# A change to a kernel

A Trainium2 kernel in raw Bass. Each change is traced through the code before it is run; then its result is given, and at the end why.

## The inputs

From the reference program:

~~~python
D_MODEL = 1024
BATCH = 1
SEQ = 512
DEPTH = 1
N_HEADS = 16
HEAD_DIM = 64
N_KV = 4
GROUP = N_HEADS // N_KV
ROPE_DIM = HEAD_DIM // 4
ROPE_THETA = 500000.0
CMP_BLOCK = 32
CMP_STRIDE = 16
CMP_HIDDEN = 4 * HEAD_DIM
SEL_BLOCK = 64
SEL_TOPK = 16
WINDOW = 512
Q_BLOCK = 128
CONV_DIM = D_MODEL
CONV_WIDTH = 31
D_FF = ((8 * D_MODEL // 3 + 255) // 256) * 256
EPS = 1e-6
SPLIT_SIZES = [N_HEADS * HEAD_DIM] + [N_KV * HEAD_DIM] * 6 + [3 * N_HEADS, CONV_DIM, CONV_DIM, D_MODEL, D_MODEL]
IN_COLS = sum(SPLIT_SIZES)
_first_inputs = first_inputs
_narrow_inputs = first_inputs
POOL_WINDOWS = (2, 4, 8, 16)
N_POOL_GROUPS = 4
POOL_WIDTH = D_MODEL // 2
POOL_GROUP = POOL_WIDTH // N_POOL_GROUPS
POOL_OUT_GROUP = D_MODEL // N_POOL_GROUPS
DN_HEADS = 8
DN_HEAD_DIM = 128
DN_WIDTH = DN_HEADS * DN_HEAD_DIM
CONV_K = 4
CHUNK = 64
D_FF_2 = 4 * D_MODEL
PLE_DIM = 256
LN_EPS = 1e-5
RMS_EPS = 1e-6
L2_EPS = 1e-6
DEEPNORM_ALPHA = (2.0 * DEPTH) ** 0.25
QKV_WIDTH = 3 * DN_WIDTH
def setup_inputs(seed=0):
    out = dict(first_inputs(seed))
    for name, value in second_inputs(seed + 1).items():
        if name != "x":
            out[name + "_2"] = value
    for name, value in third_inputs(seed + 2).items():
        if name != "x":
            out[name + "_3"] = value
    return out
def setup_inputs(seed=0):
    import zlib
    import numpy as np
    out = dict(_drawn_inputs(seed))
    spreads = {}
    factors = {'g_mix_3': 2.69, 'g_pe_3': 19.821, 'sinks_3': 4.763, 'rel_bias_3': 4.497}
    for name, (base, spread) in spreads.items():
        noise = np.random.default_rng([zlib.crc32(name.encode()), seed]).standard_normal(out[name].shape)
        drawn = base * np.exp(spread * noise) if base else spread * noise
        out[name] = __import__('jax').numpy.asarray(drawn.astype(out[name].dtype))
    for name, factor in factors.items():
        out[name] = (out[name] * factor).astype(out[name].dtype)
    return out
~~~

## The kernel

This version passes the check below. Parts that the changes do not touch are left out, as marked.

~~~python
import math
from contextlib import ExitStack
import numpy as np
import concourse.bass as bass
from concourse import mybir
F32 = mybir.dt.float32
F32R = mybir.dt.float32r
I32 = mybir.dt.int32
ALU = mybir.AluOpType
ACT = mybir.ActivationFunctionType
AX = mybir.AxisListType
P = 128
S = 512
# ... lines 14 to 25 left out
PLANS = {
    1: [("conv_gate", 16), ("qk", 16), ("token_major", 5), ("compress", 4), ("attn_gate", 8), ("conv_merge_gate", 8), ("conv_out", 8),
# ... lines 28 to 35 left out
    first, count, n = {}, {}, 0
# ... lines 37 to 54 left out
CONSTS = {
    1: places(("ident", 128), ("ones", 128), ("swap", 128), ("causal", 128), ("cmp_mask", 4 * NCMP), ("cmp_valid", 4),
# ... lines 57 to 64 left out
def constants():
# ... lines 66 to 75 left out
    put(1, "swap", ((m % DH < 8) & (k == m + 8)) | ((m % DH >= 8) & (m % DH < 16) & (k == m - 8)))
# ... lines 77 to 85 left out
    first = (m % 2 == 1) & (k == m - 1)
# ... lines 87 to 99 left out
def build(nc, t, out, blocks=(1, 2, 3)):
    ctx = ExitStack()
    FIRST, COUNT, LAST, n_units = plan(blocks)
    with ctx:
# ... lines 104 to 121 left out
        big = sb("big", [P, BIG])
# ... lines 123 to 245 left out
        mm_done = sem("mm_done")
        act_read, dve_read = sem("act_read"), sem("dve_read")
# ... lines 248 to 253 left out
        rope_table, swapped, roped = sem("rope_table"), sem("swapped"), sem("roped")
# ... lines 255 to 279 left out
        gate_scaled, proj_done, proj_kept = sem("gate_scaled"), sem("proj_done"), sem("proj_kept")
# ... lines 281 to 304 left out
        def _(sp):
# ... lines 306 to 309 left out
            with sp.Fori(1, n_units // 2) as i:
# ... lines 311 to 315 left out
        def _(pool):
# ... lines 317 to 322 left out
            def low_halves(a, b):
                with pool.Fori(a // 2, b // 2) as i:
# ... lines 325 to 382 left out
        def _(a):
# ... lines 384 to 408 left out
            def rstd(to=1, dst=None):
                a.wait_ge(var_ready, c.add("var"))
                link(a.activation(stat[:, 0], stat[:, 0], ACT.Ln))
                a.activation(stat[:, to] if dst is None else dst, stat[:, 0], ACT.Exp, scale=-0.5).then_inc(rstd_ready, 1)
# ... lines 413 to 419 left out
            def norm_out(gain, bias, dst, extra=None, between=lambda k: None):
                base = c["x_normed"]
                for k in range(KT):
                    a.wait_ge(x_scaled, base + k + 1)
                    if extra is None:
                        a.activation(HI[dst][:, k], X[:, k], ACT.Identity, bias=bias(k), scale=gain(k)).then_inc(hi_made, 1)
                    a.activation(X[:, k], X[:, k], ACT.Identity, bias=bias(k), scale=gain(k)).then_inc(x_normed, 1)
                    if extra is not None:
# ... lines 428 to 444 left out
            def loop(name, epilogue=None, begun=False):
                first, n = FIRST[name], COUNT[name]
                def two(i, begun=False):
                    for u in range(2):
                        s = (first + u) % 2
                        if u or not begun:
                            split_hi(first + 2 * i + u + 1, 1 - s)
                        if epilogue:
                            epilogue(i, u, first + 2 * i + u, s)
                if first == 0 or begun:
                    two(0, begun)
                with a.Fori(1 if first == 0 or begun else 0, n // 2) as i:
                    two(i)
# ... lines 458 to 491 left out
            def token_major(name, n, dst, func=lambda k: ACT.Copy, between=lambda k: None, copied=True, whole=False):
                base = c["tok"]
                for k in range(n + 1):
                    if k < n:
                        U = FIRST[name] + k
                        (pass_hi if whole and k == n - 1 else split_hi)(U + 1, (U + 1) % 2)
                        between(k)
                    if k < n and copied:
                        a.wait_ge(mm_done, U + 1)
                        if k >= 2:
                            a.wait_ge(tok_tr, base + k - 1)
                        a.activation(stat[:, k % 2], bank[U % 2][:], func(k)).then_inc(act_read, 1)
                    if k >= 1:
                        a.wait_ge(tok_tr, base + k)
                        for to, which in dst(k - 1):
                            ins = a.copy(to, bank[6 + (k - 1) % 2].rearrange("p (q n) -> p q n", q=TT)[:, :, which])
                        ins.then_inc(tok_kept, 1)
                c.add("read", n if copied else 0)
                c.add("tok", n)
# ... lines 511 to 518 left out
            def scaled_gate(func):
                base = c["gate_scaled"]
                def epilogue(i, u, U, s):
                    if u == 0:
                        a.wait_ge(gate_scaled, base + i + 1)
                        a.activation(tmp[:, 2], tmp[:, 2], func).then_inc(act_read, 1)
                return epilogue
            def embedding_gates(b):
                base, scaled = c["added"], c["gate_scaled"]
                tables(SIGMOID)
                for n in range(COUNT[f"ple_{b}"]):
# ... lines 530 to 543 left out
                    else:
                        a.wait_ge(gate_scaled, scaled + k + 1)
# ... lines 546 to 560 left out
            def gated(name, func, begun=False, scaled=False):
                tables(SIGMOID if func == ACT.Sigmoid else SILU)
                loop(name, (scaled_gate if scaled else gate)(func), begun)
                c.add("gate_scaled", COUNT[name] // 2 if scaled else 0)
                c.add("read", COUNT[name] // 2)
                c.add("dve_read", COUNT[name] // 2)
            def block_1():
# ... lines 568 to 620 left out
                token_major("token_major", 5, lambda k: [(V_TOK[:, k], slice(0, P))],
# ... lines 622 to 744 left out
            def block_2():
# ... lines 746 to 755 left out
                token_major("beta_a", 1, lambda k: [(BA, slice(0, 16))])
# ... lines 757 to 946 left out
            def block_3():
# ... lines 948 to 979 left out
                token_major("v_3", 5, lambda k: [(VP[:, 2 * k + h, :, halves[h]], halves[h]) for h in range(2)] if k < 4 else
# ... lines 981 to 1058 left out
        def _(v):
# ... lines 1060 to 1152 left out
            def residual_add_shifted(name, factor, between):
                first, used = FIRST[name], c["dve_read"]
                for k in range(KT):
                    if k == 1:
                        v.wait_ge(pivot_made, c.add("pivot"))
# ... lines 1158 to 1169 left out
            def residual_add_final(name):
# ... lines 1171 to 1190 left out
                for k in range(KT):
                    if k == 1:
                        v.wait_ge(pivot_made, c.add("pivot"))
# ... lines 1194 to 1214 left out
            def residual_add(name, factor=None):
                first = FIRST[name]
                with v.Fori(0, COUNT[name] // 2) as i:
                    for u in range(2):
# ... lines 1219 to 1221 left out
                        (v.tensor_tensor(x, x, o, ALU.add) if factor is None else
                         v.scalar_tensor_tensor(x, x, factor, o, ALU.mult, ALU.add)).then_inc(dve_read, 1)
                c.add("dve_read", 8)
            def residual_add_norm(name, factor=None, mean=False, between=lambda k: None):
                first, used = FIRST[name], c["dve_read"]
                for k in range(KT):
                    v.wait_ge(mm_done, first + k + 1)
                    x, o = X[:, k], bank[(first + k) % 2][:]
                    (v.tensor_tensor(x, x, o, ALU.add) if factor is None else
# ... lines 1231 to 1254 left out
            def scaled_operands(name, dst):
                first, n = FIRST[name], COUNT[name] // 2
                reads, used, made = c["act_read"], c["dve_read"], c["made"]
                with v.Fori(0, n) as i:
                    v.wait_ge(mm_done, first + 2 * i + 1)
                    v.tensor_tensor(tmp[:, 2], bank[first % 2][:], stat[:, 1], ALU.mult).then_inc(gate_scaled, 1)
# ... lines 1261 to 1276 left out
            def block_1():
# ... lines 1278 to 1473 left out
                with v.Fori(0, 4) as i:
# ... lines 1475 to 1505 left out
            def squared_relu(name, dst, scaled=False):
# ... lines 1507 to 1509 left out
                with v.Fori(0, 4) as i:
# ... lines 1511 to 1535 left out
            def block_2():
# ... lines 1537 to 1720 left out
                with v.Fori(0, 4) as i:
# ... lines 1722 to 1761 left out
            def embed(b):
# ... lines 1763 to 1765 left out
                for k in range(KT):
                    gate = tmp[:, 2 + k % 2]
                    if b == 3:
                        U = first + 1 + k + k // 5
                        v.wait_ge(mm_done, U + 1)
                        v.tensor_tensor(gate, bank[U % 2][:], stat[:, 0], ALU.mult).then_inc(gate_scaled, 1)
                    if b == 2 and k == 1:
                        v.wait_ge(pivot_made, c.add("pivot"))
# ... lines 1774 to 1907 left out
                    v.tensor_tensor(tmp[:, n % 2], tmp[:, n % 2], tmp[:, 2 + n % 2], ALU.add).then_inc(full_made, 1)
                    v.wait_ge(full_made, full + n + 1)
                    v.tensor_copy(HI[A][:, n], tmp[:, n % 2]).then_inc(hi_made, 1)
                    v.wait_ge(hi_made, made + n + 1)
                    v.tensor_tensor(LO[A][:, n], tmp[:, n % 2], HI[A][:, n].bitcast(F32), ALU.subtract).then_inc(lo_made, 1)
                c.add("made", 8)
                c.add("full", 8)
                c.add("dve_read", 8)
                residual_add_operand("w_o_3", 3, "g_mlp", B)
                variance()
                for q in range(4):
                    squared_relu(f"up_{q}_3", A, True)
                    if q == 0:
                        v.wait_ge(p_in, 32)
                        for k in range(2):
                            to_operand(P3[:, k], E, k)
                    if q < 3:
                        residual_add(f"down_{q}_3")
                residual_add_operand("down_3_3", 3, "g_pe", B)
                variance()
                embed(3)
                variance()
                for k in range(KT):
                    v.scalar_tensor_tensor(X[:, k], X[:, k], col(3, "g_final", k), stat[:, 1], ALU.mult, ALU.mult).then_inc(x_normed, 1)
            for b in blocks:
                {1: block_1, 2: block_2, 3: block_3}[b]()
        @block.tensor
        def _(pe):
            c = Count()
            def three(o, l_hi, l_lo, r_hi, r_lo, start, stop):
                pe.matmul(o, l_hi, r_hi, start=start, stop=False)
                pe.matmul(o, l_hi, r_lo, start=False, stop=False)
                return pe.matmul(o, l_lo, r_hi, start=False, stop=stop)
            def sum_squares():
                pe.wait_ge(sq_added, c.add("sq_added", KT - 1))
                pe.matmul(bank[7][:], ones, stat[:, 1], start=True, stop=True).then_inc(sq_summed, 1)
            def mean():
                pe.wait_ge(x_summed, c.add("x_summed", KT - 1))
                pe.matmul(bank[6][:], ones, stat[:, 0], start=True, stop=True).then_inc(mean_ready, 1)
            def unit(U, s, dst, nk=KT, made=None, before_last=None, to=None):
                pe.wait_ge(w_lo_ready, U + 1)
                for k in range(nk):
                    if before_last and k == nk - 1:
                        before_last()
                    if made is not None:
                        pe.wait_ge(lo_made, made + k + 1)
# ... lines 1954 to 1983 stand in the diff
                    unit(first + 2 * i + 1, (first + 1) % 2, dst)
# ... lines 1985 to 1990 stand in the diff
                    for u, k in ((0, n), (1, n - behind)):
                        s = (first + u) % 2
                        if k == 0:
                            pe.wait_ge(w_lo_ready, first + u + 1)
                        if 0 <= k < KT:
                            if u == 0:
                                pe.wait_ge(lo_made, c["made"] + k + 1)
                            ins = three(bank[s][:], w_hi[:, s, k], w_lo[:, s, k], HI[dst][:, k], LO[dst][:, k], k == 0, k == KT - 1)
                            if k == KT - 1:
                                ins.then_inc(mm_done, 1)
                c.add("made", KT)
            def pivot(ready, value, src):
                def begin():
                    pe.wait_ge(ready, value)
                    pe.matmul(bank[6][:], ones, src, start=True, stop=True).then_inc(pivot_made, 1)
                return begin
# ... lines 2007 to 2028 stand in the diff
                first = FIRST[name]
                abase, dbase = c["act_read"], c["dve_read"]
                banks_free()
                def two(i):
                    pe.wait_ge(act_read, abase + i)
                    unit(first + 2 * i, first % 2, even, made=c["made"] if fresh == even else None)
                    pe.wait_ge(dve_read, dbase + i)
                    unit(first + 2 * i + 1, (first + 1) % 2, odd, made=c["made"] if fresh == odd != even else None)
                if first == 0:
                    pair_fresh(name, even)
                with pe.Fori(1 if first == 0 else 0, COUNT[name] // 2) as i:
                    two(i)
                c.add("act_read", COUNT[name] // 2)
# ... lines 2042 to 2053 stand in the diff
                        pe.wait_ge(reader, c[key] + k)
                        if tok + k > 2:
                            pe.wait_ge(tok_kept, tok + k - 2)
                        for q in range(TT):
                            ins = pe.transpose(bank[6 + (k - 1) % 2][:, q * P:q * P + P], stat[:, (k - 1) % 2, q * P:q * P + P], ident)
# ... lines 2059 to 2064 stand in the diff
                pairs("conv_gate")
                pe.wait_ge(params_in, c.add("params", 16 * 5))
                def swap(k):
                    if k >= 2:
# ... lines 2069 to 2082 stand in the diff
                        ins = pe.transpose(bank[2 + m][:, mt * 124:(mt + 1) * 124], HID_T[:, m, mt * P:mt * P + P], ident[0:124, 0:124])
                    ins.then_inc(cmp_sum, 1)
                def one_chunk(m, n, w):
                    if n % 8 == 0:
                        pe.wait_ge(blocks_made, 2 * m + n // 8 + 1)
                    return pe.matmul(bank[6 + m][0:124, 0:256], BLOCKS[:, m, n].rearrange("p g n -> p (g n)"), w,
                                     start=n == 0, stop=n == 15)
                def values_part(k):
                    U = FIRST["compress"] + k
                    pe.wait_ge(w_loaded[U % 2], (U - U % 2) * 8 + 16)
                    for n in range(4):
                        ins = one_chunk(1, 4 * k + n, raw[:, U % 2, 256 * n:256 * n + 256])
                    ins.then_inc(mm_done, 1)
                pe.wait_ge(tok_kept, 5)
                values_part(0)
                values_part(1)
                pe.wait_ge(early_in, 32 + 64)
                for n in range(16):
                    ins = one_chunk(0, n, CW1K[:, n])
                ins.then_inc(cmp_sum, 1)
                values_part(2)
                pe.wait_ge(roped, 14)
                pe.wait_ge(hidden_ready, 1)
                turn_hidden(0)
                values_part(3)
                pe.wait_ge(hidden_ready, 2)
                for mt in range(2):
                    ins = pe.matmul(bank[6][:, 0:124], CW2K[:, mt], HID[:, 0, mt], start=mt == 0, stop=mt == 1)
                ins.then_inc(cmp_sum, 1)
                pe.wait_ge(hidden_ready, 3)
                turn_hidden(1)
                pe.wait_ge(hidden_ready, 4)
                for g in range(NKV):
                    for mt in range(2):
                        ins = pe.matmul(bank[7][0:NCMP, g * DH:(g + 1) * DH], HID[:, 1, mt, g * NCMP:(g + 1) * NCMP], CW2V[:, mt],
                                        start=mt == 0, stop=mt == 1)
                ins.then_inc(cmp_sum, 1)
                FA = FIRST["attn_gate"]
                banks_free()
                for p in range(2):
                    unit(FA + p, (FA + p) % 2, A)
                pe.wait_ge(cmp_ready, 2)
                def scores(n):
                    h, qt = n // 4, n % 4
                    g, q = h // GROUP, QUERIES[:, h, qt * P:qt * P + P]
                    n_cols = 2 * (qt + 1) * P
                    if n % (4 * GROUP) == 0:
# ... lines 2130 to 2180 left out
                    pe.wait_ge(c_kept, h + 1)
                    if n:
                        pe.wait_ge(combined, n)
                    o = bank[7][:, b * 256:b * 256 + 3 * DH].rearrange("p (x d) -> p x d", x=3)
                    for j in range(2):
                        for k in range(qt + 1):
                            pe.matmul(o[:, j], PT[:, b, j, k * P:k * P + P],
                                      V_TOK[:, 2 * j + g // 2, k, (g % 2) * DH:(g % 2) * DH + DH], start=k == 0, stop=k == qt)
                    pe.matmul(o[:, 2], PCT[:, h % 2, qt * P:qt * P + P], VC_T[:, g * DH:(g + 1) * DH],
                              start=True, stop=True).then_inc(pv_done, 1)
                def turn_heads(hp):
                    pe.wait_ge(combined, 8 * hp + 8)
                    for q in range(TT):
                        ins = pe.transpose(bank[3][:, q * P:q * P + P], O_TOK[:, hp % 2, q], ident)
                    ins.then_inc(o_turned, 1)
                pe.wait_ge(act_read, c["act_read"] + 2)
                pe.wait_ge(tok_kept, 5)
                pe.wait_ge(masks_made, 4)
                pe.wait_ge(q_lo_made, 8)
                pe.wait_ge(conv_done, KT * 3 // 4)
                N = NH * TT
                compressed_scores(0)
                scores(0)
                for n in range(N + 2):
                    if n < 6 * KT:
                        gate_filler(n)
                    if 1 <= n <= N:
                        transposes(n - 1)
                    if n + 1 < N:
                        scores(n + 1)
                    if n % 4 == 0 and n // 4 + 1 < NH:
                        compressed_scores(n // 4 + 1)
                    if n >= 2:
                        values(n - 2)
                    if n >= 11 and (n - 11) % 8 == 0 and n < N:
                        turn_heads((n - 11) // 8)
                turn_heads(7)
                c.add("act_read", 8)
                pe.wait_ge(o_read, 8)
                for k in range(KT):
                    U = FIRST["conv_merge_gate"] + k
                    if k:
                        pe.wait_ge(act_read, c["act_read"] + k - 1)
                    unit(U, U % 2, A)
                    if k == 1:
                        mean()
# ... lines 2227 to 2232 stand in the diff
                    scaled_pairs(f"ffn_up_{q}", B, q == 0)
                    single(f"ffn_down_{q}", dve_read, A, COUNT[f"ffn_up_{q}"] // 2, fresh=True,
                           pivot=pivot(pivot_ready, 1, tmp[:, 3]) if q == 2 else None)
            def next_block(b):
                if b == blocks[0]:
                    pe.wait_ge(params_in, 32)
                else:
                    pe.wait_ge(consts_in, 16 * blocks.index(b))
            def made(n):
                pe.wait_ge(lo_made, c.add("made", n))
            def projection(U, s, wait_for, between=lambda j: None):
                for j in range(KT):
                    between(j)
                    if j % 2 == 0:
                        wait_for(j // 2)
                    ins = three(bank[2 + j // 2][:], w_hi[:, s, j], w_lo[:, s, j], HI[E][:, j % 2], LO[E][:, j % 2], j % 2 == 0, j % 2 == 1)
                    if j % 2 and j < KT - 1:
                        ins.then_inc(proj_done, 1)
# ... lines 2251 to 2259 stand in the diff
                c.add("made", KT)
                c.add("act_read", 8)
# ... lines 2262 to 2269 stand in the diff
                        pe.wait_ge(w_lo_ready, U + 1)
                        if n:
                            pe.wait_ge(dve_read, dbase + 4)
                        for j in range(KT):
                            ins = three(bank[2 + j // 2][:], w_hi[:, s, j], w_lo[:, s, j], HI[E][:, j % 2], LO[E][:, j % 2],
                                        j % 2 == 0, j % 2 == 1)
                        ins.then_inc(mm_done, 1)
                        if n == 0:
                            sum_squares()
                        continue
                    pe.wait_ge(gate_scaled, gbase + (k if k == 5 else max(k - 1, 0)))
                    unit(U, s, B, made=c["made"] if k == 0 else None)
                c.add("made", KT)
                c.add("act_read", 8)
                c.add("dve_read", 8)
                c.add("gate_scaled", 8)
            def block_2():
                next_block(2)
                mean()
                sum_squares()
                single("pool_in", act_read, A, paired=True)
                token_major("beta_a", 1)
                def length_squares(k):
                    pe.wait_ge(l2_sq, k + 1)
                    for q in range(TT):
                        at = k // 8 * 32 + q * 8 + k % 8
                        ins = pe.matmul(bank[5][:, at:at + 1], tmp[:, 2 + k % 2, q * P:q * P + P], ones[:, 0:1], start=True, stop=True)
                    ins.then_inc(l2_sum, 1)
                def log_decays():
                    pe.wait_ge(dec_ready, 1)
                    dec = DEC.rearrange("p q h -> p (q h)")
                    pe.matmul(bank[4][:, 0:32], const(2, "sum", 128), dec, start=True, stop=True)
                    pe.matmul(bank[4][:, 32:64], ones, dec, start=True, stop=True)
                    pe.matmul(bank[4][:, 64:96], const(2, "half", 128), dec, start=True, stop=True).then_inc(gc_sum, 1)
                first, base = FIRST["qkv"], c["act_read"]
                banks_free()
                for k in range(24):
                    pe.wait_ge(act_read, base + max(k - 1, 0))
                    unit(first + k, (first + k) % 2, A)
                    if 4 <= k < 20:
                        length_squares(k - 4)
                    if k == 7:
                        log_decays()
                    if k == 21:
                        pe.wait_ge(rows_made, 2)
                        for q in range(TT):
# ... lines 2316 to 2321 left out
                def pool_unit(j):
                    if j == 0:
                        pe.wait_ge(w_lo_ready, U + 1)
                        made(4)
                        banks_free()
# ... lines 2327 to 2405 left out
                        if k == 0:
                            pe.wait_ge(act_read, c["act_read"] + 2 * g + n // KT)
                            pe.wait_ge(w_lo_ready, V + 1)
                        ins = three(bank[1][:], w_hi[:, s, k], w_lo[:, s, k], HI[A][:, k], LO[A][:, k], k == 0, k == KT - 1)
                        if k == KT - 1:
                            ins.then_inc(mm_done, 1)
                for h in range(9):
                    g = h - 1
                    if h < 8:
                        tokens_and_scores(h)
                    if h >= 1:
                        solve(g, 0)
                        pe.wait_ge(pool_scaled, 8)
                        head_gates(g, 0, 2)
                        outputs(g, 0)
                        head_gates(g, 2, 4)
                    else:
                        pool_unit(0)
                        pool_unit(1)
                    for l in range(1, 7):
                        if h < 8:
                            level_x(h, l)
                        if h >= 1:
                            if l in (1, 4):
                                old_state(g, 1 + l // 4)
                            if l in (2, 6):
                                solve(g, 1 + l // 3)
                            if l in (3, 5):
                                outputs(g, 1 + l // 5)
                        if h < 8:
                            level_y(h, l)
                        if h >= 1:
                            if l == 4:
                                solve(g, 2)
                            if l == 5:
                                old_state(g, 3)
                            if l == 6:
                                outputs(g, 3)
                            head_gates(g, 2 + 2 * l, 4 + 2 * l)
                        else:
                            pool_unit(l + 1)
                        if h < 8 and l == 5:
                            level_turn(h)
                    if h >= 1:
                        pe.wait_ge(o_sq, h)
                        pe.wait_ge(s_ready, 3 * g + 3)
# ... lines 2452 to 2457 stand in the diff
                def norm_sums(j):
                    if j == 5:
                        mean()
                        sum_squares()
                for n in range(2):
                    U = FIRST["proj_2"] + n
                    pe.wait_ge(w_lo_ready, U + 1)
                    projection(U, U % 2, lambda j: pe.wait_ge(proj_kept, j + 1) if n else None, (lambda j: None) if n else norm_sums)
                for q in range(4):
                    single(f"up_{q}_2", dve_read, A, paired=q == 0)
                    single(f"down_{q}_2", dve_read, B, fresh=True)
                embed_2()
                mean()
                sum_squares()
            def block_3():
                next_block(3)
                first, base = FIRST["qk_3"], c["dve_read"]
                banks_free()
                pair_fresh("qk_3", A)
                unit(first + 2, first % 2, A, to=2 + first % 2, before_last=sum_squares)
                unit(first + 3, (first + 1) % 2, A, to=2 + (first + 1) % 2)
                pe.wait_ge(bias_in, 32)
                pe.wait_ge(rel_fill, 1)
                pe.matmul(bank[5][0:8, 0:384], REL[0:33], HOT[0:33], start=True, stop=True).then_inc(bias_sum, 1)
                with pe.Fori(2, COUNT["qk_3"] // 2) as i:
                    for u in range(2):
# ... lines 2484 to 2499 stand in the diff
                    h, st = m // 4, 3 - m % 4
                    o = bank[2 + m % 3][:, 0:S - P * st]
                    if m >= 3:
                        pe.wait_ge(a_ready, m - 2)
                    pe.matmul(o, sb_keys(h)[:, st * P:st * P + P], QA[:, h // 2, st * P:],
                              start=True, stop=False, skip_group_check=True)
                    pe.matmul(o[:, 0:P], IDENT_R, CAUSAL_R, start=False, stop=False, skip_group_check=True).then_inc(z_ready, 1)
                def suffix(m):
                    h, st = m // 4, 3 - m % 4
                    o, w = bank[2 + m % 3], S - P * st
                    pe.wait_ge(l_ready, m + 1)
                    ins = pe.matmul(o[:, 0:w], const(3, "minus_sum", 128), LS[:, h % 2, st, 0:w], start=False, stop=st == 3,
                                    skip_group_check=True)
                    if st < 3:
                        if st < 2:
                            pe.wait_ge(later_added, 2 * h + 2 - st)
                        ins = pe.matmul(o[:, P:w], const(3, "minus_ones", 128), LS[:, h % 2, st + 1, 0:w - P],
                                        start=False, stop=True, skip_group_check=True)
                    ins.then_inc(suffixed, 1)
                def values(m):
                    h, st = m // 4, 3 - m % 4
                    if m % 8 == 0 and m:
                        pe.wait_ge(lo_made, c["made"] + m // 4 - 1)
                    pe.wait_ge(a_ready, m + 1)
                    pe.matmul(bank[5][:, st * P:], VP[:, h, st], tmp[:, m % 4, 0:S - P * st], start=m % 8 == 0, stop=m % 8 == 7,
                              skip_group_check=True).then_inc(pv3_done, 1)
                def window_scores(w):
                    h = w // 2
                    pe.wait_ge(sw_kept, w)
                    for j in range(2):
                        n = 2 * (w % 2) + j
                        lo = P if n == 0 else 0
                        ins = pe.matmul(bank[6][:, j * 256 + lo:j * 256 + 256], QB[:, h // 2, n * P:n * P + P],
                                        sw_keys(h // 4, h % 2)[:, (n - 1) * P + lo:(n + 1) * P], start=True, stop=True)
                    ins.then_inc(sw_qk, 1)
                def window_transposes(w):
                    pe.wait_ge(sw_scaled, w + 1)
                    pe.wait_ge(sw_pt, w)
                    for j in range(2):
                        for e in range(1 if w % 2 == j == 0 else 0, 2):
                            ins = pe.transpose(bank[7][:, j * 256 + e * P:j * 256 + e * P + P], SC[:, w % 2, j, e * P:e * P + P], ident)
                    ins.then_inc(sw_tr, 1)
                def window_values(w):
                    h = w // 2
                    pe.wait_ge(sw_pt, w + 1)
                    if w % 4 == 0 and w:
                        pe.wait_ge(lo_made, c["made"] + w // 2)
                    for j in range(2):
                        n = 2 * (w % 2) + j
                        for e in range(1 if n == 0 else 0, 2):
                            ins = pe.matmul(bank[0][:, n * P:n * P + P], VW[:, 2 * (h // 4) + h % 2, n - 1 + e], PTB[:, j, e * P:e * P + P],
                                            start=h % 2 == n == 0, stop=h % 2 == 1 and n == 3 and e == 1, skip_group_check=True)
                    ins.then_inc(sw_pv, 1)
                def gate_filler(i):
                    U = FG + i // 2
                    if i % 2 == 0:
                        pe.wait_ge(w_lo_ready, U + 1)
                        pe.wait_ge(dve_read, c["dve_read"] + i // 2)
                    for k in range(4 * (i % 2), 4 * (i % 2) + 4):
                        ins = three(bank[1], w_hi[:, U % 2, k], w_lo[:, U % 2, k], HI[A][:, k], LO[A][:, k], k == 0, k == KT - 1)
                    if i % 2:
                        ins.then_inc(mm_done, 1)
                banks_free()
                pe.wait_ge(tok_kept, c["tok"])
                pe.wait_ge(bias_placed, 4)
                pe.wait_ge(masks_made, 4 + 2)
                pe.wait_ge(pads_zero, 3 + 8)
                for i in range(34):
                    if i < 32:
                        scores(i)
                        if i % 2 == 0:
                            window_scores(i // 2)
                        gate_filler(i)
                    if 1 <= i <= 32:
                        suffix(i - 1)
                    if i % 2 == 0 and i >= 2:
                        window_transposes(i // 2 - 1)
                    if i >= 2:
                        values(i - 2)
                    if i % 2 and i >= 3:
                        window_values((i - 3) // 2)
                c.add("dve_read", 16)
                made(8)
                first, base = FIRST["up_3"], c["dve_read"]
                banks_free()
                with pe.Fori(0, 4) as i:
                    for u in range(2):
                        U, s = first + 2 * i + u, (first + u) % 2
                        pe.wait_ge(dve_read, base + 2 * i + (u - 1 if base + u else 0))
                        pe.wait_ge(w_lo_ready, U + 1)
                        for k in range(KT):
                            ins = three(bank[s if k < 4 else 2 + s][:], w_hi[:, s, k], w_lo[:, s, k], HI[B][:, k], LO[B][:, k],
# ... lines 2592 to 2597 stand in the diff
                        single_after_norm("up_0_3", B)
                    else:
                        single(f"up_{q}_3", dve_read, B)
                    single(f"down_{q}_3", dve_read, A, fresh=True)
                    if q == 0:
                        made(2)
                embed_3()
                sum_squares()
            for b in blocks:
                {1: block_1, 2: block_2, 3: block_3}[b]()
def units(w):
    K, N = w.shape
    n = -(-N // P)
    u = np.zeros((n, P, KT, P), np.float32)
    w = np.pad(w, ((0, 0), (0, n * P - N)))
    u[:, :, 0:K // P] = w.reshape(K // P, P, n, P).transpose(2, 1, 0, 3)
    return u.reshape(n, P, KT * P)
def interleave(*parts):
    return np.stack(parts, 1).reshape(-1, P, KT * P)
def embedding_units(gate, proj):
    four = proj.reshape(2, P, 2, 4, P).transpose(2, 1, 3, 0, 4).reshape(2, 1, P, KT * P)
    g = units(gate)
    return four[0], four[1], g
def vec(v):
    return np.asarray(v).reshape(-1, P).T
def stream_1(z):
    w = z["w_in"]
    edges = np.cumsum([0] + [NH * DH] + [NKV * DH] * 6 + [3 * NH] + [D] * 4)
    q, kc, vc, ks, vs, kw, vw, ng, ua, ub, ga, gc = [units(w[:, a:b]) for a, b in zip(edges[:-1], edges[1:])]
    parts = [interleave(ub, ua), kc, vc, ks, kw, q, vs, vw, ng]
    parts.append(np.asarray(z["cmp_v_w1"]).reshape(4, 4, P, 256).transpose(0, 2, 1, 3).reshape(4, P, KT * P))
    parts += [ga, gc, units(z["w_conv_out"]), units(z["w_out"])]
    for a, b in ((0, D), (D, 2 * D), (2 * D, DFF1)):
        parts.append(interleave(units(z["w_ffn_gate"][:, a:b]), units(z["w_ffn_up"][:, a:b])))
        parts.append(units(z["w_ffn_down"][a:b]))
    return parts
def stream_2(z):
    w = z["w_in_2"][0]
    edges = np.cumsum([0, D // 2, 3 * D, D, 16, D, D])
    pool, qkv, gz, ba, ga, gb = [units(w[:, a:b]) for a, b in zip(edges[:-1], edges[1:])]
    pw = z["pool_w_2"][0].reshape(4, P, 2, P).transpose(1, 0, 2, 3).reshape(1, P, KT * P)
    first, second, gates = embedding_units(z["ple_gate_w_2"][0], z["ple_proj_w_2"][0])
    parts = [pool, ba, qkv, pw, interleave(gz, gb), ga, units(z["w_out_2"][0]), first, second]
    for q in range(4):
        parts += [units(z["w_up_2"][0][:, q * D:(q + 1) * D]), units(z["w_down_2"][0][q * D:(q + 1) * D])]
    return parts + [gates]
# ... lines 2644 to 2651 left out
    first, second, gates = embedding_units(z["w_pg_3"][0], z["w_pe_3"][0])
    return parts + [first, gates[0:5], second, gates[5:8]]
def columns(z):
# ... lines 2655 to 2658 left out
    for name, key in (("g_mix", "norm_mix_g"), ("conv_b", "conv_b"), ("conv_ng", "conv_norm_g"), ("conv_nb", "conv_norm_b"),
                      ("b_conv_out", "b_conv_out"), ("g_ffn", "norm_ffn_g"), ("g_final", "norm_final_g")):
        put(1, name, vec(z[key]))
# ... lines 2662 to 2712 left out
~~~

## The check

Each version is built for the chip and then run in the instruction-level simulator with its race detector on. The run must end, and the outputs must be finite and agree with the reference within bounds. A version can fail by a data race, a semaphore race, a deadlock, NaN or inf, wrong values, a read of memory that it has not written, or a refusal by the build. The simulator fills memory that was never written with NaN and refuses most reads of bytes that still belong to an earlier tile.

## Change 1, to the kernel above

~~~diff
--- before.py
+++ after.py
@@ -1954,30 +1954,43 @@
                     ins = three(bank[s if to is None else to][:], w_hi[:, s, k], w_lo[:, s, k], HI[dst][:, k], LO[dst][:, k],
                                 k == 0, k == nk - 1)
                 ins.then_inc(mm_done, 1)
-            def banks_free():
-                pe.wait_ge(act_read, c["act_read"])
-                pe.wait_ge(dve_read, c["dve_read"])
-                if c["gate_scaled"]:
-                    pe.wait_ge(gate_scaled, c["gate_scaled"])
+            last = {"reader": None}
+            def banks_free(first=False):
+                for key, reader in (("act_read", act_read), ("dve_read", dve_read), ("gate_scaled", gate_scaled)):
+                    n = c[key] - (first and last["reader"] == key)
+                    if n > 0:
+                        pe.wait_ge(reader, n)
+            def other_bank_free():
+                if last["reader"] == "act_read":
+                    pe.wait_ge(act_read, c["act_read"])
+                if last["reader"] == "dve_read":
+                    pe.wait_ge(dve_read, c["dve_read"])
             def single_after_norm(name, dst):
                 first, base = FIRST[name], c["dve_read"]
-                banks_free()
+                banks_free(True)
                 unit(first, first % 2, dst, made=c["made"], before_last=sum_squares)
                 c.add("made", KT)
+                other_bank_free()
                 unit(first + 1, (first + 1) % 2, dst)
                 with pe.Fori(1, COUNT[name] // 2) as i:
                     for u in range(2):
                         pe.wait_ge(dve_read, base + 2 * i + u - 1)
                         unit(first + 2 * i + u, (first + u) % 2, dst)
                 c.add("dve_read", COUNT[name])
+                last["reader"] = "dve_read"
             def scaled_pairs(name, dst, fresh=False):
                 first, gbase, dbase = FIRST[name], c["gate_scaled"], c["dve_read"]
-                banks_free()
+                banks_free(True)
                 if fresh:
                     unit(first, first % 2, dst, made=c["made"], before_last=sum_squares)
                     c.add("made", KT)
+                    other_bank_free()
                     unit(first + 1, (first + 1) % 2, dst)
-                with pe.Fori(1 if fresh else 0, COUNT[name] // 2) as i:
+                else:
+                    unit(first, first % 2, dst)
+                    other_bank_free()
+                    unit(first + 1, (first + 1) % 2, dst)
+                with pe.Fori(1, COUNT[name] // 2) as i:
                     pe.wait_ge(gate_scaled, gbase + i)
                     unit(first + 2 * i, first % 2, dst)
                     pe.wait_ge(dve_read, dbase + i)
@@ -1985,6 +1998,7 @@
                 c.add("gate_scaled", COUNT[name] // 2)
                 c.add("act_read", COUNT[name] // 2)
                 c.add("dve_read", COUNT[name] // 2)
+                last["reader"] = "dve_read"
             def pair_fresh(name, dst, behind=4):
                 first = FIRST[name]
                 for n in range(KT + behind):
@@ -2007,22 +2021,23 @@
             def single(name, reader, dst, nk=KT, fresh=False, pivot=None, paired=False):
                 first, key = FIRST[name], "act_read" if reader is act_read else "dve_read"
                 base = c[key]
-                banks_free()
-                def two(i, before_last=None):
+                banks_free(not paired)
+                def two(i, before_last=None, begin=False):
                     for u in range(2):
-                        pe.wait_ge(reader, base + 2 * i + (u - 1 if base + u else 0))
+                        if begin and u:
+                            other_bank_free()
+                        if not begin:
+                            pe.wait_ge(reader, base + 2 * i + u - 1)
                         unit(first + 2 * i + u, (first + u) % 2, dst, nk, c["made"] if fresh and u == 0 else None,
                              before_last if u else None)
-                begin = 0
-                if pivot is not None:
-                    two(0, pivot)
-                    begin = 1
                 if paired:
                     pair_fresh(name, dst)
-                    begin = 1
-                with pe.Fori(begin, COUNT[name] // 2) as i:
+                else:
+                    two(0, pivot, True)
+                with pe.Fori(1, COUNT[name] // 2) as i:
                     two(i)
                 c.add(key, COUNT[name])
+                last["reader"] = key
                 if fresh:
                     c.add("made", nk)
             def pairs(name, even=0, odd=0, fresh=None):
@@ -2042,12 +2057,17 @@
                 c.add("dve_read", COUNT[name] // 2)
                 if fresh is not None:
                     c.add("made", KT)
+                last["reader"] = "dve_read"
             def token_major(name, n, between=lambda k: None, reader=act_read):
                 tok, key = c["tok"], "act_read" if reader is act_read else "dve_read"
+                banks_free(True)
                 for k in range(n + 1):
                     if k < n:
                         U = FIRST[name] + k
-                        pe.wait_ge(reader, c[key] + max(k - 1, 0))
+                        if k == 1:
+                            other_bank_free()
+                        if k:
+                            pe.wait_ge(reader, c[key] + k - 1)
                         unit(U, U % 2, A)
                         between(k)
                     if k >= 1:
@@ -2059,6 +2079,7 @@
                         ins.then_inc(tok_tr, 1)
                 c.add(key, n)
                 c.add("tok", n)
+                last["reader"] = None
             def block_1():
                 pe.wait_ge(early_in, 32)
                 sum_squares()
@@ -2069,14 +2090,17 @@
                         pe.wait_ge(roped, k - 1)
                     pe.matmul(bank[2 + k % 2][:], const(1, "swap", 128), QK[:, ROPED[k]], start=True, stop=True).then_inc(swapped, 1)
                 first, base = FIRST["qk"], c["act_read"]
-                banks_free()
+                banks_free(True)
                 for j in range(16):
+                    if j == 1:
+                        other_bank_free()
                     pe.wait_ge(act_read, base + max(j - 1, 0))
                     unit(first + j, (first + j) % 2, A)
                     if j and QK_ORDER[j - 1] < 14:
                         pe.wait_ge(act_read, base + j)
                         swap(ROPED.index(QK_ORDER[j - 1]))
                 c.add("act_read", 16)
+                last["reader"] = "act_read"
                 token_major("token_major", 5, lambda k: swap(13) if k == 0 else None)
                 def turn_hidden(m):
                     for mt in range(2):
@@ -2227,6 +2251,7 @@
                     if k == 4:
                         sum_squares()
                 c.add("act_read", KT)
+                last["reader"] = "act_read"
                 single("conv_out", dve_read, B, fresh=True)
                 single("attn_out", dve_read, A, fresh=True)
                 for q in range(3):
@@ -2251,9 +2276,11 @@
                 ins.then_inc(mm_done, 1)
             def embed_2():
                 abase = c["act_read"]
-                banks_free()
+                banks_free(True)
                 for n in range(KT):
                     U = FIRST["ple_2"] + n
+                    if n == 1:
+                        other_bank_free()
                     pe.wait_ge(act_read, abase + max(n - 1, 0))
                     unit(U, U % 2, A, made=c["made"] if n == 0 else None,
                          before_last=pivot(x_added, 1, X[:, 0]) if n == 1 else None)
@@ -2262,8 +2289,10 @@
                 c.add("dve_read", 8)
             def embed_3():
                 dbase, gbase = c["dve_read"], c["gate_scaled"]
-                banks_free()
+                banks_free(True)
                 for n in range(COUNT["ple_3"]):
+                    if n == 1:
+                        other_bank_free()
                     U = FIRST["ple_3"] + n
                     s, k = U % 2, n - 1 - n // 6
                     if n in (0, 6):
@@ -2452,6 +2481,7 @@
                         pe.matmul(bank[7][:], ones, tmp[:, 0], start=True, stop=True).then_inc(o_sum, 1)
                 c.add("act_read", 16)
                 pe.wait_ge(o_kept, 8)
+                last["reader"] = None
                 single("gate_a_2", act_read, A)
                 single("w_out_2", dve_read, B, fresh=True, pivot=pivot(dve_read, c["dve_read"] + 1, X[:, 0]))
                 made(2)
@@ -2484,16 +2514,16 @@
                         pe.wait_ge(dve_read, base + 2 * i + u - 1)
                         unit(first + 2 * i + u, (first + u) % 2, A)
                 c.add("dve_read", COUNT["qk_3"])
+                last["reader"] = "dve_read"
                 pe.wait_ge(bias_in, 32 + 16)
                 pe.wait_ge(bias_kept, 1)
                 for k in range(4):
                     pe.matmul(bank[2 + k][:], const(3, "turn", 128), BIAS_T[:, 2 * k:2 * k + 2], start=True, stop=True)\
                       .then_inc(bias_turned, 1)
-                banks_free()
+                banks_free(True)
                 U = FIRST["kb_3"]
                 unit(U, U % 2, A)
                 c.add("dve_read", 1)
-                banks_free()
                 token_major("v_3", 5, reader=dve_read)
                 FG = FIRST["gate_a_3"]
                 def scores(m):
@@ -2592,6 +2622,7 @@
                                         k % 4 == 0, k % 4 == 3)
                         ins.then_inc(mm_done, 1)
                 c.add("dve_read", 8)
+                last["reader"] = "dve_read"
                 single("w_o_3", dve_read, A, fresh=True)
                 for q in range(4):
                     if q == 0:
~~~

### Trace

1. Hunks in diff order.
- Helpers: `banks_free(first)` waits one less on the semaphore named by `last["reader"]`; `other_bank_free` supplies the missing count. Banks 0 and 1; `act_read`, `dve_read`, `gate_scaled`.
- `single_after_norm`, `scaled_pairs`: reduced wait before unit 0, full wait before unit 1; `scaled_pairs` peels trip 0.
- `single`: trip 0 peeled unless `paired`; the Fori starts at 1.
- `pairs`: records `dve_read`.
- `token_major`: `banks_free(True)` added, the reader wait at k=0 removed, `other_bank_free` at k=1, `last` set to None.
- Block 1 `qk`: reduced wait, then `other_bank_free` at j=1, `last` = `act_read`. Later, `conv_merge_gate` records `act_read`.
- `embed_2`, `embed_3`: the same split at n=1.
- Block 2 head loop: `last` None.
- Block 3: `last` after `qk_3`, reduced wait before `kb_3`, a full `banks_free()` dropped before `v_3`, `last` after the `up_3` loop.

2. Bank parity in `single`. Does the reduced wait free the bank that unit 0 writes? If the preceding phase ends at unit F-1, its bank is (F-1)%2, and the new unit writes F%2, last filled by F-2. With a preceding `dve_read` total of T, the wait is T-1, which covers F-2. Before unit F+1, `other_bank_free` waits T. Trip i=1, u=0 waits `base+1`, so unit F has been read; i=1, u=1 waits `base+2`. With COUNT 8 the last trip, i=3, waits `base+5` and `base+6`, which covers the units two back. A change of reader from act to dve also holds: trip 0 waits act T-1 then act T, and dve fully at the start. This is the right PSUM guard, since the Trainium skill's PSUM page has any two engines on one bank and quadrant collide.

3. `scaled_pairs`. The even unit's bank is read under `gate_scaled`, the odd one's under `dve_read`. `last` names `dve_read` while `gate_scaled` is waited in full, so the next phase has the even bank free. In the peeled trip 0, the old waits `gbase+0` and `dbase+0` are covered by `banks_free(True)` and `other_bank_free`. Trips 1 onward keep `gbase + i` and `dbase + i`. No fault there.

4. Peeling with a pivot: `two(0, pivot, True)` passes `before_last if u else None`, so the pivot matmul runs in unit 1 before its last k, as before. In the paired case `banks_free(not paired)` is the full wait, as `pair_fresh` needs because it interleaves both banks.

5. `qk` in block 1. `pairs("conv_gate")` ends with a dve-read odd unit. At j=0 dve is waited to T-1 and act in full; at j=1 `other_bank_free` waits dve T. Banks are safe. The swaps are ordered separately: for each j from 1 to 15, `pe.wait_ge(act_read, base + j)` precedes `swap(ROPED.index(QK_ORDER[j - 1]))`. At j=1 the swap of item 0 needs count base+1; at j=8 item 7 needs base+8; at j=15 item 14 needs base+15. Item 15 is not handled in this loop.

6. Where is item 15 swapped? The next call is `token_major("token_major", 5, lambda k: swap(13) if k == 0 else None)`. There are 14 roped items, indices 0 to 13, and the loop passes over the first fifteen entries of QK_ORDER. The one swap placed outside is number 13, so it takes the sixteenth entry. The values of QK_ORDER are left out, but the split of calls and `pe.wait_ge(roped, 14)` fit only this reading. Its data in `QK[:, ROPED[13]]` then belongs to `qk` unit 15, whose ScalarE read is counted as base+16.

7. What ordered swap(13) before? `c.add("act_read", 16)` makes c equal to base+16. Old `token_major` at k=0 executed `pe.wait_ge(reader, c[key] + max(k - 1, 0))`, that is `act_read >= base+16`, before `unit` and `between(0)`. That wait guarded the bank and also the QK operand.

8. What orders it now? `last["reader"]` is `act_read`, so `banks_free(True)` waits base+16-1 = base+15. At k=0 neither `if k == 1` nor `if k` fires. Then `unit(U, U % 2, A)` runs and `between(0)` issues swap(13), whose matmul reads `QK[:, ROPED[13]]`. The full base+16 arrives only at k=1, through `other_bank_free`, after that read on the same queue.

9. Could another wait close it? Inside `swap`, `if k >= 2: pe.wait_ge(roped, k - 1)` gives roped >= 12, which concerns twelve earlier items and protects the swap's own bank 2 + 13%2 = 3. Inside `unit`, `pe.wait_ge(w_lo_ready, U + 1)` concerns the weights of the first token-major unit. ScalarE's `loop` and `token_major` pattern calls `split_hi` for unit U+1 before its epilogue on unit U, so the weights of this unit are split before unit 15 of `qk` is evacuated. The block's exact ScalarE lines are left out, but ScalarE's `token_major` at k=0 splits only U+1, so U's split is done earlier. `made` is None in this call, so no `lo_made` wait exists. PE's own `mm_done` on `qk` unit 15 starts the ScalarE evacuation and says nothing about its end.

10. The conflict: ScalarE writes the sixteenth QK slice while TensorE's swap matmul reads it, with PE having observed only base+15. The intervening unit is 24 matmuls of 512 columns, longer than one copy, so in simulated time the bytes may well be present. That makes stale or never-written data less likely than a report of two unordered accesses. Elapsed time is not an ordering; a cross-engine read after write needs a wait that covers the write.

11. Remaining places. The end of `token_major`: at k=n PE waits reader c+n before the last transposes, so `last = None` with a full count next is sound. `beta_a` with n=1 never reaches `other_bank_free`, but k=1 waits act c+1, which includes the older count. `v_3` after `kb_3`: `last` is `dve_read`, c-1 covers every `qk_3` read, unit 0 writes the bank opposite `kb_3`, and k=1 waits c. It has no `between`, so no operand is exposed.

12. `embed_2` waits dve in full at n=1 before unit 1. `embed_3` n=0 writes banks 2 to 5 and not bank s; n=1 writes the other bank after `other_bank_free`. Both are sound. Block 3's entry and the `qkv` phase use the full `banks_free()`, so a stale `last` does no harm there. `conv_out` after `conv_merge_gate` has act c-1, then act c before unit 1. Fresh operands remain guarded by `lo_made`.

13. Weighing. The bank rotation is consistent at every inspected transition. The one dependency lost is the operand wait for swap(13) at k=0 of block 1's token-major phase: count 15 of 16 where 16 is needed. It is met early in the kernel and is missing from every schedule. The forecast is that the race detector will report QK's last roped slice, written by ScalarE and read by TensorE with nothing between. The remaining doubt is the left-out ScalarE code for `qk`, which could order the weight split after the evacuation.

Verdict before the run: it fails with a data race (chance of passing: 10 in 100).

### Result

The version failed with a data race.

~~~text
RaceCondition: Single-core race (core 0)
READ(big) without proper synchronization with prior op WRITE(big) which is Activation instruction #108, but this READ is only synchronized with Activation instructions through #107.
Prior Instruction I-551 : ACT Activation wait:S[mm_done]>=32 out=[dt.float32@big_set+8688:[[21592, 128], [1, 512]]] in=[dt.float32@bank_set+512:[[4096, 128], [1, 512]], 0, 0.125, 0] func=ActivationFunctionType.Copy  update:S[act_read]++1
Current Instruction I-10223 :  PE Matmult wait:S[roped]>=12 out=[dt.float32@bank_set+1536:[[4096, 128], [1, 512]]] in=[dt.float32@big_set+8688:[[21592, 128], [1, 512]], dt.float32@cst_set+256:[[1553, 128], [1, 128]]] start_tensor_calc=True stop_tensor_calc=True tile_size=(128, 128) tile_position=(0, 0)  update:S[swapped]++1
~~~

## Trying a fix

Step 8 found it: TensorE's I-10223, `swap(13)`, reads `big_set+8688` synchronized only through Activation #107, while #108, I-551, writes that slice with the sixteenth `act_read` increment. The repair must supply that full count before this operand is read, leaving unit 0's reduced bank wait.

~~~diff
--- before.py
+++ after.py
@@ -2102,5 +2102,5 @@
                 c.add("act_read", 16)
                 last["reader"] = "act_read"
-                token_major("token_major", 5, lambda k: swap(13) if k == 0 else None)
+                token_major("token_major", 5, lambda k: (pe.wait_ge(act_read, c["act_read"]), swap(13)) if k == 0 else None)
                 def turn_hidden(m):
                     for mt in range(2):
~~~

Inside `between(0)` the count `c["act_read"]` still includes all 16 `qk` evacuations and none of the token-major ones, so the wait covers I-551. That evacuation needs only `mm_done` 32, already issued, so no cycle is visible. The other reduced waits guard banks whose second unit waits in full, and fresh operands keep `lo_made`. A later fault that the first race hid, likely in left-out code, is the remaining risk. Chance of passing: 87 in 100.

The patched version passed the check.

The pass confirms that the count of `act_read` before `swap(13)` was the missing order (not run on a chip). The patch cures it and keeps unit 0's reduced wait; it gives up issuing that swap before the last `qk` copy ends.

"the sixteenth `act_read` increment" is so only within `qk`: `conv_gate` adds 8, so it is the 24th. "whose second unit waits in full" fails for `kb_3` and `beta_a`, which have one unit.

## Why change 1 failed

A wait that frees a bank may also order an operand. Before the change, `pe.wait_ge(reader, c[key] + max(k - 1, 0))` at k=0 freed unit 0's bank and also ordered the operand of `swap(13)`.

The message reports the unordered read, and the Trainium skill's big-picture page calls unsynchronised concurrent access to the same memory a real hazard. Chip harm is unclear (not run): 24 matmuls separate the reduced wait from the swap and would probably hide the copy, but nothing orders them.

The trace in hindsight. The forecast was right, by the right cause: step 8 decided it.

Step 5 is false in "for each j from 1 to 15", said of a wait preceding a swap. The guard `QK_ORDER[j - 1] < 14` limits it. With 14 roped items and `swap(13)` outside, the loop likely issues 13 swaps for the 15 values of j from 1 to 15, so two of those trips have neither that wait nor a swap.

Step 6 rested on the left-out `QK_ORDER`; `mm_done>=32` confirms that the last `qk` unit feeds `swap(13)`. Step 13 left ScalarE's `qk` lines open as a possible ordering; the message shows that none reached this read.

To carry over. When a wait that frees a PSUM bank is weakened or moved later, list every instruction issued between the old and new places, callbacks such as `between(k)` included, and check which of their reads and writes relied on the old count.
